# A change to a kernel

A Trainium2 kernel in raw Bass. Each change is traced through the code before it is run; then its result is given, and at the end why.

## The inputs

From the reference program:

~~~python
D_MODEL = 2048
BATCH = 1
SEQ = 256
DEPTH = 1
CHUNK = 64
EPS = 1e-6
GMLP_BLOCK = 128
GMLP_WIDTH = D_MODEL // 2
GMLP_GROUPS = 8
GMLP_GROUP_DIM = GMLP_WIDTH // GMLP_GROUPS
HEAD_DIM = 64
N_Q_HEADS = 16
N_KV_HEADS = 4
GQA_GROUP = N_Q_HEADS // N_KV_HEADS
WINDOW = 128
WINDOW_CHUNKS = WINDOW // CHUNK
Q_WIDTH = N_Q_HEADS * HEAD_DIM
KV_WIDTH = N_KV_HEADS * HEAD_DIM
N_BUCKETS = 32
MAX_DISTANCE = 128
D_FF = 4 * D_MODEL
CONV_WIDTH = 3
OFF_U = 0
OFF_V = OFF_U + GMLP_WIDTH
OFF_Q = OFF_V + GMLP_WIDTH
OFF_K = OFF_Q + Q_WIDTH
OFF_KV = OFF_K + KV_WIDTH
OFF_GA = OFF_KV + KV_WIDTH
OFF_GB = OFF_GA + D_MODEL
IN_COLS = OFF_GB + D_MODEL
kernel_name = "hybrid_gmlp_swa_sink_block"
_drawn_inputs = setup_inputs
def setup_inputs(seed: int = 0) -> dict:
    key = jax.random.key(seed)
    ks = jax.random.split(key, 20)
    f32 = jnp.float32
    nrm = lambda k, shp, sc: jax.random.normal(k, shp, f32) * sc
    return {
        "x": nrm(ks[0], (BATCH, SEQ, D_MODEL), 1.0),
        "ln_pre_mix": 1.0 + nrm(ks[1], (D_MODEL,), 0.05),
        "w_in": nrm(ks[2], (D_MODEL, IN_COLS), D_MODEL ** -0.5),
        "ln_v_g": 1.0 + nrm(ks[3], (GMLP_WIDTH,), 0.05),
        "ln_v_b": nrm(ks[4], (GMLP_WIDTH,), 0.02),
        "w_spatial": nrm(ks[5], (GMLP_GROUPS, GMLP_BLOCK, GMLP_BLOCK), GMLP_BLOCK ** -0.5),
        "b_spatial": 1.0 + nrm(ks[6], (GMLP_GROUPS, GMLP_BLOCK), 0.1),
        "rel_bias": nrm(ks[7], (N_BUCKETS, N_Q_HEADS), 0.2),
        "sinks": nrm(ks[8], (N_Q_HEADS,), 0.5),
        "w_a_out": nrm(ks[9], (GMLP_WIDTH, D_MODEL), GMLP_WIDTH ** -0.5),
        "w_b_out": nrm(ks[10], (Q_WIDTH, D_MODEL), Q_WIDTH ** -0.5),
        "w_o": nrm(ks[11], (D_MODEL, D_MODEL), D_MODEL ** -0.5),
        "ln_post_mix": 1.0 + nrm(ks[12], (D_MODEL,), 0.05),
        "ln_pre_ffn": 1.0 + nrm(ks[13], (D_MODEL,), 0.05),
        "w_up": nrm(ks[14], (D_MODEL, 2 * D_FF), D_MODEL ** -0.5),
        "conv_w": nrm(ks[15], (CONV_WIDTH, 2 * D_FF), CONV_WIDTH ** -0.5),
        "w_down": nrm(ks[16], (D_FF, D_MODEL), D_FF ** -0.5),
        "ln_post_ffn": 1.0 + nrm(ks[17], (D_MODEL,), 0.05),
    }
def setup_inputs(seed=0):
    import zlib
    import numpy as np
    out = dict(_drawn_inputs(seed))
    spreads = {}
    factors = {'ln_v_b': 5.617, 'sinks': 8.0}
    for name, (base, spread) in spreads.items():
        noise = np.random.default_rng([zlib.crc32(name.encode()), seed]).standard_normal(out[name].shape)
        drawn = base * np.exp(spread * noise) if base else spread * noise
        out[name] = __import__('jax').numpy.asarray(drawn.astype(out[name].dtype))
    for name, factor in factors.items():
        out[name] = (out[name] * factor).astype(out[name].dtype)
    return out
~~~

## The kernel

This version passes the check below. Parts that the changes do not touch are left out, as marked.

~~~python
import math
from contextlib import ExitStack
import concourse.bass as bass
from concourse import mybir
ALU = mybir.AluOpType
ACT = mybir.ActivationFunctionType
AX = mybir.AxisListType
F32 = mybir.dt.float32
F32R = mybir.dt.float32r
P = 128
S = 256
T = S // P
D = 2048
KD = D // P
# ... lines 15 to 30 left out
UNIT = 2048
HALF = UNIT // 2
RAW = 4
RING = 4
GC = 256
SW = 1024
STORED = FF // GC - 2
# ... lines 38 to 45 left out
N_WO = N_Y + 2 * 2 * D // GC
# ... lines 47 to 56 left out
def block_program(nc, x, x_t, pre_gains, w_in, ln_v_g, ln_v_b, w_spatial, b_spatial, rel_bias, sinks, w_a_out, w_b_out,
# ... lines 58 to 65 left out
    with ExitStack() as ctx:
        def sb(name, shape, dt=F32):
            return ctx.enter_context(nc.sbuf_tensor(name, shape, dt))
        def sem(name):
            return ctx.enter_context(nc.semaphore(name))
        raw = sb("raw", [P, RAW, UNIT])
        w_hi = sb("w_hi", [P, RING, HALF], F32R)
        w_lo_padded = sb("w_lo", [P, RING, HALF + P], F32R)
        w_lo = w_lo_padded[:, :, 0:HALF]
        w_lo_shifted = [w_lo_padded[:, slot, 2:2 + HALF] for slot in range(RING)]
        actT = sb("actT", [P, KD, 2, S], F32R)
# ... lines 77 to 140 left out
        forms = actT[:].rearrange("p k a s -> p (k a s)")
        B1, B2, BT, BLK = 0, 512, 1536, 512
        b_hi, b_lo = forms[:, 0:7 * BLK], forms[:, 7 * BLK:14 * BLK]
        s_hi, s_lo = forms[:, 7168:7680], forms[:, 7680:8192]
        a_hi, a_lo = a_parts[:, 0, :], a_parts[:, 1, :]
        pair_hi, pair_lo = b_hi[:, 0:2 * BLK], b_lo[:, 0:2 * BLK]
        b22_parts = ((b_hi[:, 2 * BLK:BT], b_lo[:, 2 * BLK:BT]), (forms[:, 14 * BLK:15 * BLK], forms[:, 15 * BLK:16 * BLK]))
# ... lines 148 to 157 left out
        def two(v):
            return v.rearrange("p (b c) -> p b c", b=2)
        def quarters(block):
            return block.rearrange("p (a b c) -> p a b c", a=2, b=2)
# ... lines 162 to 168 left out
        raw_landed = [sem(f"raw_landed{i}") for i in range(RAW)]
# ... lines 170 to 182 left out
        hi_ready = sem("hi_ready")
        lo_ready = sem("lo_ready")
        half_used = sem("half_used")
        copied = sem("copied")
        summed = sem("summed")
# ... lines 188 to 238 left out
        form_summed = sem("form_summed")
        form_hi = sem("form_hi")
        form_lo = sem("form_lo")
# ... lines 242 to 254 left out
        x_lo_landed = [sem(f"x_lo_landed{i}") for i in range(RING // 2)]
# ... lines 256 to 259 left out
        LAST_SQ, LAST_SUM = (22, 23), (24, 25)
# ... lines 261 to 267 left out
        SUMS, HALVES_HI = 7, 5
        class Sweep:
            def __init__(self, index, start, units, sevens, src, sums, s123, s4, p_bank, behind=None, block_sums=None):
                self.index, self.start, self.units, self.sevens = index, start, units, sevens
                self.src, self.sums, self.s123, self.s4, self.p_bank = src, sums, s123, s4, p_bank
                self.stored = FIRST[0] if index == 1 else 0
                self.block_sums = sums if block_sums is None else block_sums
                self.place = behind.place + 2 * (behind.units - len(behind.sevens)) if behind else 0
                self.ring_start = behind.ring_start if behind else start
                self.middle = range(sevens[0], sevens[-1] + 1)
                self.left = range(sevens[-1] + 1, units)
                self.done = (behind.done if behind else []) + [start + 2 * u + j + 1 for u in range(units)
                                                               if u not in sevens for j in range(2)]
                self.sevens_done = start + 2 * sevens[-1] + 2
        WO_SEVENS = (3, 5)
        wo_sweep = Sweep(0, N_WO, KD // 2, WO_SEVENS, gates, wo_sums, wo_s123, wo_s4, 0)
        down0 = Sweep(1, N_DOWN, FF // P // 2, DOWN_SEVENS[0], ffT, yn[0], None, None, 0)
        down1 = Sweep(2, N_DOWN + FF // P, FF // P // 2, DOWN_SEVENS[1], ffT, yn[1], None, None, 4, behind=down0, block_sums=sums1)
        FORMS = (0, len(WO_SEVENS), len(WO_SEVENS) + len(DOWN_SEVENS[0]))
        class Unit:
            def __init__(self, sweep, u):
                self.sweep = sweep
                self.k = 2 * u
                self.before = sweep.start + 2 * u
                self.slot = u % RAW
                self.landed = 16 * (self.before // 2 // RAW + 1)
                sevens = [x for x in sweep.sevens if x < u]
                self.forms = FORMS[sweep.index] + len(sevens)
                self.place = sweep.place + 2 * (u - len(sevens))
                self.freed = sweep.start + 2 * (sevens[-1] + 1 if sevens else 0)
                self.seven = u in sweep.sevens
                self.first = u == sweep.sevens[0]
                self.last = u == sweep.sevens[-1]
                self.early_sums = self.first or self.seven and u - 2 not in sweep.sevens
            def free_at(self, j):
                place = self.place + j
                return self.sweep.done[place - RING] if place >= RING else self.sweep.ring_start + place - RING + 1
        WO_SUMS, WO_HALVES, DOWN_SUMS, DOWN_HI, DOWN_LO = SUMS * FORMS[1], HALVES_HI * FORMS[1], 3, 4, 3
        class DownUnit(Unit):
# ... lines 307 to 312 stand in the diff
                used = [w.start + 2 * v + 2 for w in (down0, down1) for v in w.sevens]
                self.part_free = used[n - 2] if n > 1 else N_DOWN
                self.last_seven_done = used[n - 1] if n else N_DOWN
                self.pair = self.place % RING // 2
                before = [Unit(w, v) for w in (down0, down1)[:sweep.index] for v in range(w.stored, STORED)
                          if v not in w.sevens and (w is not sweep or v < u)]
                self.x_lo_at = 16 * (1 + sum(v.place % RING // 2 == self.pair for v in before))
        CONV = 6
        YS = 3
        def head_at(i):
            return i // REP * REP + i % 2 * 2 + i % REP // 2
        def att_base(kv, n):
            return kv * sum(ATT) + n * ATT[0]
        block = ctx.enter_context(nc.Block())
        @block.sync
        def _(sp):
            def load(m, slot, src):
                if not (isinstance(m, int) and m == 0):
                    sp.wait_ge(lo_ready, 8 * m + (2 * slot - 6))
                dst = raw[:, slot, :].rearrange("p (k c) -> p k c", k=src.shape[1])
                sp.dma_start(dst, src).then_inc(raw_landed[slot], 16)
            def load_x(i):
                k0, k1 = XPIECES[i]
# ... lines 336 to 343 left out
            for c in range(2):
                sp.dma_start(raw[:, 0, c * 512:(c + 1) * 512], w_in[:, 0, OFF_V + c * 512:OFF_V + (c + 1) * 512])\
                  .then_inc(first_half_landed[c], 16)
            load_x(1)
            for c, landed in enumerate((second_half_landed, raw_landed[0])):
                sp.dma_start(raw[:, 0, HALF + c * 512:HALF + (c + 1) * 512],
                             w_in[:, 1, OFF_V + c * 512:OFF_V + (c + 1) * 512]).then_inc(landed, 16)
            for k, landed in ((2, third_half_landed), (3, raw_landed[1])):
                load_x(k)
                sp.dma_start(raw[:, 1, k % 2 * HALF:(k % 2 + 1) * HALF], w_in[:, k, OFF_V:OFF_V + SW]).then_inc(landed, 16)
# ... lines 354 to 380 left out
            for s in range(RAW):
                sp.wait_ge(lo_ready, N_UP + 2 * s - 6)
                both = w_up[:, 4 * s:4 * s + 4, :].rearrange("p k (g c) -> p g k c", g=2)[:, :, :, 0:GC]
                sp.dma_start(raw[:, s, :].rearrange("p (g k c) -> p g k c", g=2, k=4), both).then_inc(raw_landed[s], 16)
# ... lines 385 to 395 left out
            def load_token_forms(unit):
                parts = token_forms[unit.k // 2, :, :]
                if unit.seven:
                    if unit.part_landed > 16:
                        sp.wait_ge(half_used, unit.part_free)
                    sp.dma_start(s_parts[:, unit.part, :].bitcast(F32), parts[:, P:12 * P]).then_inc(s_parts_landed[unit.part], 16)
# ... lines 402 to 405 left out
            for sweep in (down0, down1):
                for u in range(sweep.units):
                    unit = DownUnit(sweep, u)
                    sp.wait_ge(lo_ready, unit.before - 6)
                    sp.dma_start(raw[:, unit.slot, :].rearrange("p (k c) -> p k c", k=2),
                                 w_down[:, unit.k:unit.k + 2, (sweep.index - 1) * SW:sweep.index * SW])\
                      .then_inc(raw_landed[unit.slot], 16)
# ... lines 413 to 418 left out
            sp.wait_ge(lo_ready, down1.sevens_done)
# ... lines 420 to 442 left out
        def _(act):
            def split(m, h, fresh=False, free=None):
                if fresh and h == 2:
                    act.wait_ge(third_half_landed, 16)
                else:
                    act.wait_ge(raw_landed[h // 2], 16 * m + 16)
                if not fresh:
                    act.wait_ge(half_used, 8 * m + (h - RING + 1 if free is None else free))
                act.activation(w_hi[:, h % RING, :], raw[:, h // 2, h % 2 * HALF:(h % 2 + 1) * HALF], ACT.Copy)\
                   .then_inc(hi_ready, 1)
            def split_xs(m, h, src, free=None):
                act.wait_ge(half_used, 8 * m + (h - RING + 1 if free is None else free))
                act.activation(xs[:, 0, h % RING, :], src, ACT.Copy)
                split(m, h, free=free)
            def copy_out(g, bank, used):
                act.wait_ge(half_used, used)
                if not (isinstance(g, int) and g == 0):
                    act.wait_ge(summed, g)
# ... lines 461 to 466 left out
            def split_rows(which, before, quarter):
                for k in range(4 * quarter, 4 * quarter + 4):
                    act.wait_ge(tr_done, before + k + 1)
                    act.activation(actT[:, k, 0, :], ps[:, 4 + k % 4, 0:S], ACT.Copy, scale=gvec[:, which, k:k + 1])\
                       .then_inc(hi_split, 1)
            def split_early(m, h):
                act.wait_ge(raw_landed[h // 2], 16 * m + 16)
                act.activation(early_hi[h], raw[:, h // 2, h % 2 * HALF:(h % 2 + 1) * HALF], ACT.Copy).then_inc(hi_ready, 1)
            def split_first_rows(which, before, t):
                tokens = slice(t * P, (t + 1) * P)
                for k in range(4):
                    act.wait_ge(tr_done, before + 4 * t + k + 1)
# ... lines 479 to 482 left out
            def root(col, t, before):
                act.wait_ge(ms_done, before + t + 1)
# ... lines 485 to 491 left out
            for c, ready in enumerate((first_columns_ready, hi_ready)):
                act.wait_ge(first_half_landed[c], 16)
                act.activation(w_hi[:, 0, c * 512:(c + 1) * 512], raw[:, 0, c * 512:(c + 1) * 512], ACT.Copy).then_inc(ready, 1)
            for c, (landed, ready) in enumerate(((second_half_landed, first_columns_ready), (raw_landed[0], hi_ready))):
                act.wait_ge(landed, 16)
# ... lines 497 to 620 left out
            def y_turn(i, first=False):
                m = i + N_Y // 8
                g = 4 * i + G_Y
                for h in range(8):
# ... lines 625 to 642 left out
                    if h == (4 if first else 3):
                        if first:
                            act.wait_ge(scaled, G_Y)
                        for off in (0, KD):
                            part = gates[:, bass.ds(4 * i + off, 4), :]
                            act.activation(part, part, ACT.Sigmoid).then_inc(sig_done, 1)
# ... lines 649 to 652 left out
            y_turn(0, first=True)
            with act.Fori(1, (N_WO - N_Y) // 8) as i:
                y_turn(i)
            def round_given(unit):
                block = raw[:, unit.slot, :]
                act.wait_ge(raw_landed[unit.slot], unit.landed)
                act.wait_ge(half_used, unit.freed)
                act.activation(b_hi[:, B2:BT], block[:, 2 * BLK:4 * BLK], ACT.Copy).then_inc(form_hi, 1)
                act.activation(b_hi[:, B1:B2], block[:, 0:BLK], ACT.Copy).then_inc(form_hi, 1)
                act.activation(a_hi, given(unit), ACT.Copy).then_inc(form_hi, 1)
            def round_sums(unit):
                n = SUMS * unit.forms
                sums = unit.sweep.sums
                act.wait_ge(form_summed, n + 2)
                act.activation(b_hi[:, BT:BT + 2 * BLK], sums[:, 0, :], ACT.Copy).then_inc(form_hi, 1)
                act.wait_ge(form_summed, n + 6)
                act.activation(s_hi[:, 0:3 * P], unit.sweep.s123, ACT.Copy)
                act.activation(s_hi[:, 3 * P:4 * P], unit.sweep.s4, ACT.Copy).then_inc(form_hi, 1)
                act.wait_ge(form_summed, n + 7)
                act.activation(b_hi[:, BT + 2 * BLK:BT + 4 * BLK], sums[:, 1, :], ACT.Copy).then_inc(hi_ready, 2)
            def b_half(unit, j):
                slot = (unit.place + j) % RING
                act.wait_ge(half_used, unit.free_at(j))
# ... lines 676 to 687 stand in the diff
            def round_block_sums(unit):
                sums = unit.sweep.block_sums
                act.wait_ge(form_summed, unit.summed + 1)
                if unit.turn:
                    act.wait_ge(middle_products_done, unit.turn)
                act.activation(b_hi[:, BT:BT + 2 * BLK], sums[:, 0, :], ACT.Copy).then_inc(form_hi, 1)
                act.wait_ge(form_summed, unit.summed + 3)
                act.wait_ge(half_used, unit.last_seven_done)
                act.activation(b_hi[:, BT + 2 * BLK:BT + 4 * BLK], sums[:, 1, :], ACT.Copy).then_inc(hi_ready, 2)
            def middle(sweep, behind_first=None):
                for u in sweep.middle:
                    unit = Unit(sweep, u) if sweep is wo_sweep else DownUnit(sweep, u)
                    if unit.seven and sweep is wo_sweep:
# ... lines 701 to 712 stand in the diff
                act.activation(sweep.sums[:, 1, 0:BLK], ps[:, sweep.p_bank, :], ACT.Copy).then_inc(u_copied, 1)
            act.wait_ge(br_lo, 4)
            for t in range(T):
                act.dma_start(x2[:, t, :], x[t * P:(t + 1) * P, :]).then_inc(x2_landed[t], 16)
            act.dma_start(gain, ln_post_mix.partition_broadcast(P)).then_inc(small["gain"], 16)
            for h in range(2 * WO_SEVENS[0]):
                b_half(Unit(wo_sweep, h // 2), h % 2)
                if h == 1:
                    copy_out(G_UP - 2, 0, N_WO - 2)
                if h == 3:
                    copy_out(G_UP - 1, 2, N_WO)
            act.wait_ge(y_step, YS * D // GC)
            middle(wo_sweep)
            for h in range(wo_sweep.left[0] * 2, KD):
                if h == KD - 1:
                    copy_p1(wo_sweep)
                b_half(Unit(wo_sweep, h // 2), h % 2)
            for i in range(2):
                m = N_WO // 8 + 2 + i
                for h in range(8):
                    split_xs(m, h, gates[:, 8 * i + h, :])
                    if i == 0 and h == 3:
                        for t in range(T):
# ... lines 736 to 780 left out
            def up_turn(it, forms=True, first_forms=False):
                m = it + N_UP // 8
                for h in range(8):
                    split(m, h)
                    if forms and h == 2:
# ... lines 786 to 791 left out
            up_turn(1, forms=False)
# ... lines 793 to 838 left out
        def _(dve):
            def split(m, h, shifted=True):
                dve.wait_ge(hi_ready, 8 * m + (h + 1))
                lo = w_lo_shifted[h % RING] if shifted else w_lo[:, h % RING, :]
                dve.tensor_tensor(lo, raw[:, h // 2, h % 2 * HALF:(h % 2 + 1) * HALF],
                                  w_hi[:, h % RING, :].bitcast(F32), ALU.subtract).then_inc(lo_ready, 1)
            def split_xs(m, h, src):
                dve.wait_ge(hi_ready, 8 * m + (h + 1))
                dve.tensor_tensor(xs[:, 1, h % RING, :], src, xs[:, 0, h % RING, :].bitcast(F32), ALU.subtract)
                split(m, h, shifted=False)
            def add_out(g, bank, dst):
                dve.wait_ge(copied, g + 1)
                dve.tensor_tensor(dst, ps[:, bank:bank + 2, 0:S], lo_part, ALU.add).then_inc(summed, 1)
            def add_scaled(g, bank, dst):
                add_out(g, bank, dst)
                dve.wait_ge(summed, g + 1)
# ... lines 855 to 859 left out
            def recip(col, t, before):
                dve.wait_ge(rt_done, before + t + 1)
                dve.reciprocal(stat[:, RECIP + col + t:RECIP + col + t + 1], stat[:, ROOT + col + t:ROOT + col + t + 1])\
                   .then_inc(rs_done, 1)
                dve.wait_ge(rs_done, before + t + 1)
            def split_x(k):
# ... lines 866 to 869 left out
                dve.scalar_tensor_tensor(out=actT[:, k, 1, :], in0=xT[:, k, :], scalar=gvec[:, 0, k:k + 1],
                                         in1=actT[:, k, 0, :].bitcast(F32), op0=ALU.mult,
                                         op1=ALU.subtract).then_inc(lo_split, 1)
            def split_rows(which, before, quarter):
                for k in range(4 * quarter, 4 * quarter + 4):
                    dve.wait_ge(hi_split, before + k + 1)
                    dve.scalar_tensor_tensor(out=actT[:, k, 1, :], in0=ps[:, 4 + k % 4, 0:S],
                                             scalar=gvec[:, which, k:k + 1], in1=actT[:, k, 0, :].bitcast(F32),
                                             op0=ALU.mult, op1=ALU.subtract).then_inc(lo_split, 1)
            def split_early(m, h):
                dve.wait_ge(hi_ready, 8 * m + (h + 1))
                dve.tensor_tensor(early_lo[h], raw[:, h // 2, h % 2 * HALF:(h % 2 + 1) * HALF],
                                  early_hi[h].bitcast(F32), ALU.subtract).then_inc(lo_ready, 1)
            def split_first_rows(which, before, t):
                tokens = slice(t * P, (t + 1) * P)
                for k in range(4):
                    dve.wait_ge(hi_split, before + 4 * t + k + 1)
                    dve.scalar_tensor_tensor(out=actT[:, k, 1, tokens], in0=ps[:, 4 + k, tokens],
                                             scalar=gvec[:, which, k:k + 1], in1=actT[:, k, 0, tokens].bitcast(F32),
                                             op0=ALU.mult, op1=ALU.subtract).then_inc(lo_split, 1)
# ... lines 890 to 992 left out
            def gate_turn(kv, n, first=False):
# ... lines 994 to 1028 left out
                dve.tensor_tensor(sc, sc, spread(TOP), ALU.subtract).then_inc(att, 1)
                dve.tensor_tensor(soft[:, SHIFT, :], sink[:, heads], soft[:, TOP, :], ALU.subtract).then_inc(att, 1)
# ... lines 1031 to 1057 left out
            def branch(g, bank, c, which, is_out=False):
                done = YS * c
                if which == 0:
                    if not is_out:
                        add_out(g, bank, ysum)
                    dve.wait_ge(summed, g + 1)
                    dve.tensor_tensor(yprod, ysum, gates[:, bass.ds(2 * c, 2), :], ALU.mult).then_inc(y_step, 1)
                else:
                    dve.wait_ge(y_step, done + 1)
                    add_out(g, bank, ysum)
                    dve.wait_ge(summed, g + 1)
# ... lines 1069 to 1071 left out
            def y_turn(i, first=False):
                m = i + N_Y // 8
                g = 4 * i + G_Y
                for h in range(8):
                    if first and h in (1, 3):
                        for q in (h - 1, h):
                            dve.wait_ge(br_hi, q + 1)
                            src = uT[:, 4 * q:4 * q + 4, :] if q < 2 else qT[:, 4 * q - G8:4 * q - G8 + 4, :]
                            dve.tensor_tensor(actT[:, 4 * q:4 * q + 4, 1, :], src,
                                              actT[:, 4 * q:4 * q + 4, 0, :].bitcast(F32), ALU.subtract)\
# ... lines 1082 to 1103 left out
            def sweep_out(bank, t, dst, gains, ready, count):
                dve.wait_ge(ready, count)
                dve.tensor_tensor(two(dst), ps[:, bank + 2 * t:bank + 2 * t + 2, :], two(gains), ALU.mult)\
                   .then_inc(sw_out, 1)
            def sum_forms(unit, done):
                n = SUMS * unit.forms
                sweep = unit.sweep
                block = raw[:, unit.slot, :]
                t13, t2, t4 = two(sweep.sums[:, 0, :]), sweep.sums[:, 1, 0:BLK], sweep.sums[:, 1, BLK:2 * BLK]
                b21, b22 = block[:, 2 * BLK:3 * BLK], block[:, 3 * BLK:4 * BLK]
# ... lines 1114 to 1116 left out
                dve.wait_ge(lo_ready, done)
                dve.wait_ge(raw_landed[unit.slot], unit.landed)
                dve.tensor_tensor(s1, a21, a22, ALU.add).then_inc(form_summed, 1)
                dve.tensor_tensor(t13, quarters(block)[:, :, 1, :], quarters(block)[:, 0, :, :], ALU.subtract).then_inc(form_summed, 1)
                dve.wait_ge(form_summed, n + 1)
                dve.tensor_tensor(s2, s1, a11, ALU.subtract).then_inc(form_summed, 1)
                dve.tensor_tensor(s3, a11, a21, ALU.subtract).then_inc(form_summed, 1)
                dve.wait_ge(form_summed, n + 2)
                dve.tensor_tensor(t2, b22, sweep.sums[:, 0, 0:BLK], ALU.subtract).then_inc(form_summed, 1)
                dve.wait_ge(form_summed, n + 3)
                dve.tensor_tensor(sweep.s4, a12, s2, ALU.subtract).then_inc(form_summed, 1)
                dve.wait_ge(form_summed, n + 5)
                dve.tensor_tensor(t4, b21, t2, ALU.subtract).then_inc(form_summed, 1)
            def sum_blocks(unit, done):
                sums = unit.sweep.block_sums
                block = raw[:, unit.slot, :]
                t2, t4 = sums[:, 1, 0:BLK], sums[:, 1, BLK:2 * BLK]
                b21, b22 = block[:, 2 * BLK:3 * BLK], block[:, 3 * BLK:4 * BLK]
                dve.wait_ge(lo_ready, done)
                dve.wait_ge(raw_landed[unit.slot], unit.landed)
                dve.tensor_tensor(two(sums[:, 0, :]), quarters(block)[:, :, 1, :], quarters(block)[:, 0, :, :], ALU.subtract)\
                   .then_inc(form_summed, 1)
                dve.wait_ge(form_summed, unit.summed + 1)
                dve.tensor_tensor(t2, b22, sums[:, 0, 0:BLK], ALU.subtract).then_inc(form_summed, 1)
                dve.wait_ge(form_summed, unit.summed + 2)
                dve.tensor_tensor(t4, b21, t2, ALU.subtract).then_inc(form_summed, 1)
            def rest(lo, full, hi):
                return dve.tensor_tensor(lo, full, hi.bitcast(F32), ALU.subtract)
            def rest_of_given(unit):
                n = HALVES_HI * unit.forms
                dve.wait_ge(form_hi, n + 1)
                rest(b_lo[:, B2:BT], raw[:, unit.slot, 2 * BLK:4 * BLK], b_hi[:, B2:BT]).then_inc(form_lo, 1)
                dve.wait_ge(form_hi, n + 2)
                rest(b_lo[:, B1:B2], raw[:, unit.slot, 0:BLK], b_hi[:, B1:B2]).then_inc(form_lo, 1)
                dve.wait_ge(form_hi, n + 3)
                rest(a_lo, given(unit), a_hi).then_inc(form_lo, 1)
            def rest_of_sums(unit):
                n = HALVES_HI * unit.forms
                sweep = unit.sweep
                dve.wait_ge(form_hi, n + 4)
                rest(b_lo[:, BT:BT + 2 * BLK], sweep.sums[:, 0, :], b_hi[:, BT:BT + 2 * BLK]).then_inc(form_lo, 1)
                dve.wait_ge(form_hi, n + 5)
                rest(s_lo[:, 0:3 * P], sweep.s123, s_hi[:, 0:3 * P])
                rest(s_lo[:, 3 * P:4 * P], sweep.s4, s_hi[:, 3 * P:4 * P]).then_inc(form_lo, 1)
# ... lines 1161 to 1193 stand in the diff
                rest(xs[:, 1, slot, :], unit.sweep.src[:, unit.k + j, :], xs[:, 0, slot, :])
                rest(w_lo[:, slot, :], raw[:, unit.slot, j * HALF:(j + 1) * HALF], w_hi[:, slot, :]).then_inc(lo_ready, 1)
            def middle(sweep):
                for u in sweep.middle:
                    unit, after = Unit(sweep, u), Unit(sweep, u + 1)
                    if unit.seven:
                        if not unit.early_sums:
                            sum_forms(unit, unit.before)
                        rest_of_given(unit)
                        rest_of_sums(unit)
                    else:
                        if after.early_sums:
                            sum_forms(after, unit.before)
                        b_half(unit, 0)
                        b_half(unit, 1)
            def sum_products(sweep):
                u, n = sweep.sums, 4 * sweep.index
                p5, p6, p7 = (ps[:, sweep.p_bank + q, :] for q in (1, 2, 3))
                dve.wait_ge(u_copied, sweep.index + 1)
                dve.tensor_tensor(u[:, 1, BLK:SW], p6, u[:, 1, 0:BLK], ALU.add).then_inc(u_summed, 1)
                dve.wait_ge(u_summed, n + 1)
                dve.tensor_tensor(u[:, 0, 0:BLK], p7, u[:, 1, BLK:SW], ALU.add).then_inc(u_summed, 1)
                dve.tensor_tensor(u[:, 1, BLK:SW], p5, u[:, 1, BLK:SW], ALU.add).then_inc(u_summed, 1)
                dve.wait_ge(u_summed, n + 2)
                dve.tensor_tensor(u[:, 0, BLK:SW], p5, u[:, 0, 0:BLK], ALU.add).then_inc(u_summed, 1)
            def add_sums(sweep, used):
                dve.wait_ge(half_used, used)
                dve.wait_ge(u_summed, 4 * sweep.index + 4)
                for t in range(T):
                    part = two(sweep.sums[:, t, :])
                    dve.tensor_tensor(part, ps[:, 4 + 2 * t:6 + 2 * t, :], part, ALU.add).then_inc(c_summed, 1)
            for h in range(2 * WO_SEVENS[0]):
                unit = Unit(wo_sweep, h // 2)
                if h == 2 * WO_SEVENS[0] - 1:
                    sum_forms(Unit(wo_sweep, WO_SEVENS[0]), unit.before + 1)
                b_half(unit, h % 2)
# ... lines 1230 to 1234 left out
            middle(wo_sweep)
            for h in range(wo_sweep.left[0] * 2, KD):
                if h == KD - 1:
                    sum_products(wo_sweep)
                b_half(Unit(wo_sweep, h // 2), h % 2)
            for i in range(2):
                m = N_WO // 8 + 2 + i
                for h in range(8):
                    split_xs(m, h, gates[:, 8 * i + h, :])
                    if i == 0 and h == 3:
                        add_sums(wo_sweep, 8 * m)
# ... lines 1246 to 1251 left out
            def residual(piece, t, parts=1):
# ... lines 1253 to 1258 left out
                for c0 in range(piece * XC, (piece + 1) * XC, width):
                    part = x1[:, t, c0:c0 + width]
                    dve.scalar_tensor_tensor(out=part, in0=part,
# ... lines 1262 to 1267 left out
            def first_columns_mean(sweep_col, i, sq_count, tot_count):
                dve.wait_ge(sq_done, sq_count)
                part = stat[:, LAST_SUM[i]:LAST_SUM[i] + 1]
                dve.tensor_tensor(part, stat[:, sweep_col + 1:sweep_col + 2], stat[:, sweep_col + T + 1:sweep_col + T + 2],
                                  ALU.add).then_inc(tot_done, 1)
                dve.wait_ge(tot_done, tot_count)
                dve.tensor_scalar(part, part, 1.0 / D, EPS, ALU.mult, ALU.add).then_inc(tot_done, 1)
# ... lines 1275 to 1318 left out
            def conv(g, local, it, src, dst, tile0):
                done = CONV * local
                dve.wait_ge(summed, g + 1)
# ... lines 1322 to 1358 left out
            def sum_tokens(it):
# ... lines 1360 to 1366 left out
                dve.tensor_tensor(s3, a11, a21, ALU.subtract).then_inc(tokens_summed, 1)
                dve.wait_ge(tokens_summed, 4 * it - 7)
                dve.tensor_tensor(s2, s1, a11, ALU.subtract).then_inc(tokens_summed, 1)
                dve.wait_ge(tokens_summed, 4 * it - 5)
                dve.tensor_tensor(s4, a12, s2, ALU.subtract).then_inc(tokens_summed, 1)
            def rest_of_tokens(it):
                dve.wait_ge(tokens_hi, 2 * it - 2)
                dve.tensor_tensor(st_x_lo, ffT[:, bass.ds(2 * it - 4, 2), :], st_x_hi.bitcast(F32), ALU.subtract)
                dve.tensor_tensor(st_s_lo, token_sums[:], st_s_hi.bitcast(F32), ALU.subtract).then_inc(tokens_lo, 1)
# ... lines 1376 to 1394 left out
            def rest_of_u():
                for t in range(T):
                    dve.wait_ge(u_rounded, t + 1)
                    dve.tensor_tensor(u_lo[:, t * SW:(t + 1) * SW], yn[1][:, t, :],
                                      u_hi[:, t * SW:(t + 1) * SW].bitcast(F32), ALU.subtract).then_inc(u_rest, 1)
# ... lines 1400 to 1434 left out
            def result(t, sweep, outs, c0=0, c1=SW):
                dve.wait_ge(sw_out, outs)
                part = x1[:, t, sweep * SW + c0:sweep * SW + c1]
# ... lines 1438 to 1456 left out
        def _(pe):
# ... lines 1458 to 1463 left out
            def half_a(m, h, k0, bank, rows_before):
                early = h < EARLY
                hi, lo = (early_hi[h], early_lo[h]) if early else (w_hi[:, h % RING, :], w_lo[:, h % RING, :])
                pe.wait_ge(hi_ready, 8 * m + (h + 1))
# ... lines 1468 to 1472 left out
                pe.wait_ge(lo_ready, 8 * m + (h + 1))
# ... lines 1474 to 1478 left out
            def wide_of_tile(m, h, t, columns, bank, rows_before):
                tokens = slice(t * P, (t + 1) * P)
                pe.wait_ge(hi_ready, 8 * m + (h + 1))
# ... lines 1482 to 1491 left out
            def narrow_early(m, h, columns, bank):
                pe.wait_ge(lo_ready, 8 * m + (h + 1))
# ... lines 1494 to 1498 left out
            def pair_a(m, h0, k0, k_first, k_last, bank, lo_first=False, branch_lo=False, wide_next=False):
                def run_hi(signal):
                    for h in (h0, h0 + 1):
                        pe.wait_ge(hi_ready, 8 * m + (h + 1))
# ... lines 1503 to 1511 left out
                def run_lo(signal):
                    for h in (h0, h0 + 1):
                        pe.wait_ge(lo_ready, 8 * m + (h + 1))
# ... lines 1515 to 1531 left out
            def half_b(ready, slot, bank, first, last):
                x_hi, x_lo = xs[:, 0, slot, :], xs[:, 1, slot, :]
                pe.wait_ge(lo_ready, ready)
# ... lines 1535 to 1543 left out
            def last_halves(m, between=None, products=None):
                def tile(t, h, columns):
                    tokens = slice(t * P, (t + 1) * P)
                    slot = h % RING
# ... lines 1548 to 1552 left out
                for h in range(4, 8):
                    if products and h == 7:
                        products()
                    pe.wait_ge(lo_ready, 8 * m + (h + 1))
# ... lines 1557 to 1565 left out
            def half_v(k):
                slot = k % RING
# ... lines 1568 to 1571 left out
                else:
                    pe.wait_ge(lo_split, k + 1)
                    pe.wait_ge(hi_ready, k + 1)
                for xpart, wpart in ((x_hi, w_hi), (x_lo, w_hi), (x_hi, w_lo)):
                    if wpart is w_lo:
                        pe.wait_ge(lo_ready, k + 1)
                    elif k < 2 and xpart is x_lo:
                        pe.wait_ge(lo_split, k + 1)
                    for c in range(2):
                        if k < 2 and c == 1 and xpart is x_hi and wpart is w_hi:
                            pe.wait_ge(hi_ready, k + 1)
# ... lines 1583 to 1588 left out
            def bank_free(g):
                if not (isinstance(g, int) and g < 2):
                    pe.wait_ge(summed, g - 1)
# ... lines 1592 to 1677 left out
            for kv in range(HKV):
                for n in range(T):
                    j = 2 * kv + n
                    after = {5: lambda: gate_and_probs(kv, n)}
                    if n == 0:
                        after[1] = lambda: scores_and_values(kv)
                    elif kv == HKV - 1:
                        after[7] = lambda: values(kv)
                    group_turn(j + N_GATE // 8, 2 * j + G_GATE, after)
# ... lines 1687 to 1694 left out
            def b_turn(m, bank, halves, first=False, last=False):
                for h in halves:
                    half_b(8 * m + (h + 1), h % RING, bank, first and h == 0, last and h == 7)
            def seven_products(unit):
                p_bank, c_bank = unit.sweep.p_bank, 4 - unit.sweep.p_bank
                down = unit.sweep is not wo_sweep
                given_hi, given_lo, sums_hi, sums_lo = a_hi, a_lo, s_hi, s_lo
                if down:
                    given_hi = a_parts[:, unit.part, :]
                    parts = s_parts[:, unit.part, :]
                    given_lo, sums_hi, sums_lo = parts[:, 0:3 * P], parts[:, 3 * P:7 * P], parts[:, 7 * P:11 * P]
                def a_given(q):
                    return given_hi[:, q * P:(q + 1) * P], given_lo[:, q * P:(q + 1) * P]
                def a_sum(q):
                    return sums_hi[:, q * P:(q + 1) * P], sums_lo[:, q * P:(q + 1) * P]
                def b(at):
                    return b_hi[:, at:at + BLK], b_lo[:, at:at + BLK]
                def together(products):
                    for x_part, y_part in ((0, 0), (0, 1), (1, 0)):
                        for x, y, bank, alone in products:
                            ins = pe.matmul(ps[:, bank, :], x[x_part], y[y_part],
                                            start=(unit.first and alone and x_part + y_part == 0),
                                            stop=(unit.last and alone and x_part == 1))
                    return ins
                p1 = (a_given(0), b(B1), p_bank, True)
                p2 = (a_given(2), b(B2), c_bank + 2, False)
                p3 = (a_sum(3), b22_parts[unit.part] if down else b(B2 + BLK), c_bank + 3, False)
                p4 = (a_given(1), b(BT + 3 * BLK), c_bank, False)
                p5 = (a_sum(0), b(BT), p_bank + 1, True)
                p6 = (a_sum(1), b(BT + 2 * BLK), p_bank + 2, True)
                p7 = (a_sum(2), b(BT + BLK), p_bank + 3, True)
                if down:
                    pe.wait_ge(form_hi, unit.hi + 3)
                    pe.wait_ge(s_parts_landed[unit.part], unit.part_landed)
                pe.wait_ge(form_lo, unit.lo + 1 if down else HALVES_HI * unit.forms + 3)
                firsts = together((p1, p2))
                if down:
                    firsts.then_inc(first_products_done, 1)
                pe.wait_ge(form_lo, unit.lo + 3 if down else HALVES_HI * unit.forms + 5)
                middles = together((p3, p5, p7))
                if down:
                    middles.then_inc(middle_products_done, 1)
                pe.wait_ge(lo_ready, unit.before + 2)
                together((p4, p6)).then_inc(half_used, 2)
            def ordinary(unit, j, first=False, last=False):
                if unit.sweep is not wo_sweep and unit.stored and j == 0:
                    pe.wait_ge(x_lo_landed[unit.pair], unit.x_lo_at)
                half_b(unit.before + j + 1, (unit.place + j) % RING, 4 - unit.sweep.p_bank, first, last)
            def middle(sweep):
                for u in sweep.middle:
                    unit = Unit(sweep, u) if sweep is wo_sweep else DownUnit(sweep, u)
                    if unit.seven:
                        seven_products(unit)
                    else:
                        ordinary(unit, 0)
                        ordinary(unit, 1)
            for h in range(2 * WO_SEVENS[0]):
                ordinary(Unit(wo_sweep, h // 2), h % 2, first=h == 0)
            pe.wait_ge(summed, G_UP)
            middle(wo_sweep)
            for h in range(wo_sweep.left[0] * 2, KD):
                ordinary(Unit(wo_sweep, h // 2), h % 2, last=h == KD - 1)
# ... lines 1757 to 1791 left out
            for place in range(2, 8):
                half_a(m, place, place // 2 * 4, place % 2 * 2, KD + 4)
                if place in (2, 4):
                    turn_rows(place // 2 + 1)
# ... lines 1796 to 1798 left out
            def add_products():
                pe.wait_ge(u_rest, T)
                for part in (u_hi, u_lo):
                    for bank in range(4):
                        pe.matmul(ps[:, bank, :], ident_r, part[:, bank * BLK:(bank + 1) * BLK], start=False, stop=False)
            for h in range(2 * FIRST[0]):
                ordinary(DownUnit(down0, h // 2), h % 2, first=h == 0)
            pe.wait_ge(summed, G_END)
            middle(down0)
            for h in range(down0.left[0] * 2, FF // P):
                ordinary(DownUnit(down0, h // 2), h % 2, last=h == FF // P - 1)
            pe.wait_ge(u_summed, 8)
            for h in range(2 * FIRST[1]):
                ordinary(DownUnit(down1, h // 2), h % 2, first=h == 0)
            pe.wait_ge(c_summed, 2 * T)
            middle(down1)
# ... lines 1815 to 1852 left out
~~~

## The check

Each version is built for the chip and then run in the instruction-level simulator with its race detector on. The run must end, and the outputs must be finite and agree with the reference within bounds. A version can fail by a data race, a semaphore race, a deadlock, NaN or inf, wrong values, a read of memory that it has not written, or a refusal by the build. The simulator fills memory that was never written with NaN and refuses most reads of bytes that still belong to an earlier tile.

## Change 1, to the kernel above

~~~diff
--- before.py
+++ after.py
@@ -307,6 +307,8 @@
             def __init__(self, sweep, u):
                 super().__init__(sweep, u)
                 self.stored = sweep.stored <= u < STORED
+                self.second = self.seven and u - 1 in sweep.sevens and u + 1 in sweep.middle and u + 1 not in sweep.sevens
+                self.behind_second = not self.seven and u in sweep.middle and u - 1 in sweep.sevens and u - 2 in sweep.sevens
                 n = self.forms - FORMS[1]
                 self.summed, self.hi, self.lo = WO_SUMS + DOWN_SUMS * n, WO_HALVES + DOWN_HI * n, WO_HALVES + DOWN_LO * n
                 self.turn, self.part, self.part_landed = n, n % 2, 16 * (n // 2 + 1)
@@ -676,12 +678,14 @@
                 act.activation(xs[:, 0, slot, :], unit.sweep.src[:, unit.k + j, :], ACT.Copy)
                 act.wait_ge(raw_landed[unit.slot], unit.landed)
                 act.activation(w_hi[:, slot, :], raw[:, unit.slot, j * HALF:(j + 1) * HALF], ACT.Copy).then_inc(hi_ready, 1)
-            def round_given_blocks(unit):
+            def round_given_blocks(unit, between=None):
                 block = raw[:, unit.slot, :]
                 act.wait_ge(raw_landed[unit.slot], unit.landed)
                 act.wait_ge(half_used, unit.part_free)
                 act.activation(b22_parts[unit.part][0], block[:, 3 * BLK:4 * BLK], ACT.Copy).then_inc(form_hi, 1)
                 act.activation(a_parts[:, unit.part, :], given(unit), ACT.Copy).then_inc(form_hi, 1)
+                if between:
+                    between()
                 if unit.turn:
                     act.wait_ge(first_products_done, unit.turn)
                 act.activation(two(pair_hi), quarters(block)[:, :, 0, :], ACT.Copy).then_inc(form_hi, 1)
@@ -701,12 +705,14 @@
                         round_given(unit)
                         round_sums(unit)
                     elif unit.seven:
-                        round_given_blocks(unit)
+                        after = DownUnit(sweep, u + 1)
+                        round_given_blocks(unit, between=(lambda: b_half(after, 0)) if unit.second else None)
                         round_block_sums(unit)
                         if unit.first and behind_first:
                             behind_first()
                     else:
-                        b_half(unit, 0)
+                        if sweep is wo_sweep or not unit.behind_second:
+                            b_half(unit, 0)
                         b_half(unit, 1)
             def copy_p1(sweep):
                 act.wait_ge(half_used, sweep.sevens_done)
@@ -1161,33 +1167,72 @@
                 dve.wait_ge(hi_ready, unit.before + 2)
                 rest(b_lo[:, BT + 2 * BLK:BT + 4 * BLK], sweep.sums[:, 1, :], b_hi[:, BT + 2 * BLK:BT + 4 * BLK])\
                     .then_inc(lo_ready, 2)
-            def rest_of_given_blocks(unit):
-                block = raw[:, unit.slot, :]
-                dve.wait_ge(form_hi, unit.hi + 3)
-                rest(two(pair_lo), quarters(block)[:, :, 0, :], two(pair_hi)).then_inc(form_lo, 1)
-                rest(b22_parts[unit.part][1], block[:, 3 * BLK:4 * BLK], b22_parts[unit.part][0]).then_inc(form_lo, 1)
-            def rest_of_block_sums(unit):
-                sums = unit.sweep.block_sums
-                dve.wait_ge(form_hi, unit.hi + 4)
-                rest(b_lo[:, BT:BT + 2 * BLK], sums[:, 0, :], b_hi[:, BT:BT + 2 * BLK]).then_inc(form_lo, 1)
-                dve.wait_ge(hi_ready, unit.before + 2)
-                rest(b_lo[:, BT + 2 * BLK:BT + 4 * BLK], sums[:, 1, :], b_hi[:, BT + 2 * BLK:BT + 4 * BLK])\
-                    .then_inc(lo_ready, 2)
+            def stored_half(unit, j):
+                slot = (unit.place + j) % RING
+                dve.wait_ge(hi_ready, unit.before + j + 1)
+                rest(w_lo[:, slot, :], raw[:, unit.slot, j * HALF:(j + 1) * HALF], w_hi[:, slot, :]).then_inc(lo_ready, 1)
             def stored_unit(unit):
                 for j in range(2):
-                    slot = (unit.place + j) % RING
-                    dve.wait_ge(hi_ready, unit.before + j + 1)
-                    rest(w_lo[:, slot, :], raw[:, unit.slot, j * HALF:(j + 1) * HALF], w_hi[:, slot, :]).then_inc(lo_ready, 1)
+                    stored_half(unit, j)
+            def half_behind_second(unit, seven):
+                slot = unit.place % RING
+                dve.wait_ge(hi_ready, seven.before + 1)
+                rest(w_lo[:, slot, :], raw[:, unit.slot, 0:HALF], w_hi[:, slot, :]).then_inc(lo_ready, 1)
+            def block_differences(unit, previous):
+                block = raw[:, unit.slot, :]
+                dve.wait_ge(form_lo, previous.lo + 3)
+                dve.wait_ge(raw_landed[unit.slot], unit.landed)
+                dve.tensor_tensor(two(unit.sweep.block_sums[:, 0, :]), quarters(block)[:, :, 1, :], quarters(block)[:, 0, :, :],
+                                  ALU.subtract).then_inc(form_summed, 1)
+            def second_difference(unit, previous):
+                sums = unit.sweep.block_sums
+                dve.wait_ge(form_summed, unit.summed + 1)
+                dve.wait_ge(lo_ready, previous.before + 2 + previous.second)
+                dve.tensor_tensor(sums[:, 1, 0:BLK], raw[:, unit.slot, 3 * BLK:4 * BLK], sums[:, 0, 0:BLK], ALU.subtract)\
+                   .then_inc(form_summed, 1)
+            def rest_of_second_block(unit):
+                dve.wait_ge(form_hi, unit.hi + 1)
+                rest(b22_parts[unit.part][1], raw[:, unit.slot, 3 * BLK:4 * BLK], b22_parts[unit.part][0]).then_inc(form_lo, 1)
+            def last_difference(unit):
+                sums = unit.sweep.block_sums
+                dve.wait_ge(form_summed, unit.summed + 2)
+                dve.tensor_tensor(sums[:, 1, BLK:2 * BLK], raw[:, unit.slot, 2 * BLK:3 * BLK], sums[:, 1, 0:BLK], ALU.subtract)\
+                   .then_inc(form_summed, 1)
+            def rest_of_pair(unit):
+                dve.wait_ge(form_hi, unit.hi + 3)
+                rest(two(pair_lo), quarters(raw[:, unit.slot, :])[:, :, 0, :], two(pair_hi)).then_inc(form_lo, 1)
+            def rest_of_first_sums(unit):
+                dve.wait_ge(form_hi, unit.hi + 4)
+                rest(b_lo[:, BT:BT + 2 * BLK], unit.sweep.block_sums[:, 0, :], b_hi[:, BT:BT + 2 * BLK]).then_inc(form_lo, 1)
+            def rest_of_second_sums(unit):
+                dve.wait_ge(hi_ready, unit.before + 2)
+                rest(b_lo[:, BT + 2 * BLK:BT + 4 * BLK], unit.sweep.block_sums[:, 1, :], b_hi[:, BT + 2 * BLK:BT + 4 * BLK])\
+                    .then_inc(lo_ready, 2)
             def down_middle(sweep):
+                previous = None
                 for u in sweep.middle:
-                    unit = DownUnit(sweep, u)
-                    if not unit.seven:
-                        stored_unit(unit)
+                    unit, after = DownUnit(sweep, u), DownUnit(sweep, u + 1)
+                    if unit.seven:
+                        if unit.first:
+                            rest_of_second_block(unit)
+                        else:
+                            second_difference(unit, previous)
+                            rest_of_second_block(unit)
+                            last_difference(unit)
+                        rest_of_pair(unit)
+                        rest_of_first_sums(unit)
+                        if after.seven:
+                            block_differences(after, unit)
+                        if unit.second:
+                            half_behind_second(after, unit)
+                        rest_of_second_sums(unit)
+                        previous = unit
                     else:
-                        if not unit.first:
-                            sum_blocks(unit, unit.before)
-                        rest_of_given_blocks(unit)
-                        rest_of_block_sums(unit)
+                        if not unit.behind_second:
+                            stored_half(unit, 0)
+                        if after.seven:
+                            block_differences(after, previous)
+                        stored_half(unit, 1)
             def b_half(unit, j):
                 slot = (unit.place + j) % RING
                 dve.wait_ge(hi_ready, unit.before + j + 1)
~~~

### Trace

1. The diff, in order.
 - DownUnit gains `second` (a seven behind a seven, followed by an ordinary unit in the middle) and `behind_second` (that ordinary unit).
 - ACT `round_given_blocks` gains `between`, placed after the `b22_parts` and `a_parts` copies and before `first_products_done`. It touches xs, w_hi and hi_ready.
 - ACT `middle` passes `b_half(after, 0)` as `between` and skips it later for `behind_second`.
 - DVE: `rest_of_given_blocks` and `rest_of_block_sums` are replaced by smaller functions. They touch block_sums, b_lo, b22_parts, w_lo, form_summed, form_lo and lo_ready. `down_middle` is reordered.
 - No hunk touches PE or SP.

2. Hunk 1, names. `u + 1 in sweep.middle` keeps `second` false on the last middle unit. `DownUnit(sweep, u + 1)` just past the middle has n equal to the count of sevens so far, and `used[n - 1]` exists because `used` lists the sevens of both sweeps. No index error follows.

3. ACT counts on hi_ready. Take a seven with before = B that is `second`; the ordinary unit behind it has before = B+2. ACT increments +1 for the ordinary's half 0 (B+1), then +2 for the second sums (B+3), then +1 for half 1 (B+4). DVE `half_behind_second` waits `seven.before + 1` = B+1, which only the early half can bring. `rest_of_second_sums` waits B+2; from B+1 the value goes straight to B+3, so only the sums' copy satisfies it. `stored_half(unit, 1)` waits B+2+1+1 = B+4. These close.

4. lo_ready in the same stretch goes B+1, B+3, B+4. PE `seven_products` waits `unit.before + 2` = B+2, first met at B+3. PE `ordinary(after, 0)` waits B+3, by when w_lo of half 0 was written at B+1. SP reloads the seven's raw slot at `unit.before - 6` of the unit four later, B+8-6 = B+2, again met only at B+3, after all DVE reads of that block. ACT's reads of it came before hi_ready B+3, which DVE waited for.

5. Can the early ACT half block? `b_half` waits half_used at `free_at(0)`, that is `done[place - RING]`, the done count of an ordinary half two ordinary units back. PE reaches that without needing anything of the present seven. The raw load of the ordinary unit waits lo_ready B+2-6 = B-4, already past. There is no cycle.

6. form_hi on ACT. With H = unit.hi: b22 brings H+1, a_parts H+2, pair_hi H+3, first sums H+4. `between` adds none. DVE `rest_of_second_block` waits H+1, `rest_of_pair` H+3, `rest_of_first_sums` H+4. Each matches its writer.

7. form_summed. For a non-first seven: `block_differences` +1, `second_difference` +2, `last_difference` +3, all on DVE. ACT waits `unit.summed + 1` and `+ 3`, as before. The first seven's differences were already made outside `down_middle` in the old code (`if not unit.first`); those calls are in left-out lines, but `sum_blocks` is still defined.

8. Reuse of block_sums. `block_differences` overwrites sums[:, 0] behind `form_lo, previous.lo + 3`. With the new order that is reached after `rest_of_first_sums`, which waited for ACT's copy H+4. So both readers of sums[:, 0] are done. The DVE reading of sums[:, 0] by an earlier `second_difference` precedes this through form_summed. For sums[:, 1], `second_difference` waits `previous.before + 2 + previous.second`: B+2 after a plain seven, B+3 after a `second` one. Both come only from `rest_of_second_sums`, which itself waited for ACT. This closes.

9. form_lo, with L = unit.lo. The old DVE code gave
 `rest(two(pair_lo), ...)` → L+1, `rest(b22_parts[unit.part][1], ...)` → L+2, sums → L+3.
 The new `down_middle` calls, for the first seven, `rest_of_second_block(unit)`, then `rest_of_pair(unit)`, then `rest_of_first_sums(unit)`. That gives b22 low → L+1, pair_lo → L+2, sums → L+3. The total is still 3, so DOWN_LO = 3 holds, but the first two meanings have swapped. For later sevens the order is the same: b22 before pair.

10. Who consumes L+1? PE, unchanged:
 `pe.wait_ge(form_hi, unit.hi + 3)`
 `pe.wait_ge(form_lo, unit.lo + 1 if down else ...)`
 `firsts = together((p1, p2))`.
 p1 uses `b(B1)` and p2 uses `b(B2)`, so columns 0:512 and 512:1024 of b_hi and b_lo. `pair_lo = b_lo[:, 0:2 * BLK]` is exactly columns 0:1024. These matmuls therefore read pair_lo, at parts (0, 1) of `together`.

11. Numbers for the first seven of down0: n = 0, H = 5*2 = 10, L = 10. ACT brings form_hi to 11; DVE writes b22 low and brings form_lo to 11. ACT copies pair_hi and brings form_hi to 13. PE now has form_hi ≥ 13 and form_lo ≥ 11 and, once the parts have landed, starts p1 and p2. DVE's `rest_of_pair` waits for that same form_hi 13, then writes b_lo[:, 0:1024] and only on completion brings form_lo to 12. The write and the matmul read have one common predecessor and no edge between them.

12. Could another PE wait order them? `s_parts_landed` comes from an SP DMA gated by half_used, with no DVE step of this unit in it. An earlier `lo_ready` wait on PE concerns earlier halves; `lo_ready, unit.before + 2` comes only after the firsts and middles. `form_lo, unit.lo + 3` also comes after firsts. Nothing orders the pair write before p1.

13. The same holds for a later seven. There b22 low can be made long before the pair, because `rest_of_second_block` needs only H+1 and `last_difference` stands between. After a `second` seven's `between`, the gap before pair_hi grows further. PE's waits (H+3, L+1 and the parts landed) do not cover the pair, so it can read b_lo of the previous seven or a half-written one. ACT's `first_products_done` wait protects the previous reader of the pair, not this one.

14. The remaining consumers: p3 reads b22 low after L+3, p5 and p7 read b_lo[BT:] after L+3, p4 and p6 wait lo_ready. Those hold. Semaphore increments on form_lo all come from DVE in a chain, so the fault is not two increments competing for a wait; the wait simply names the wrong product.

15. Weighing. Steps 3 to 8 leave the counts, slots and progress intact. Steps 9 to 11 show DVE's write of b_lo[:, 0:1024] and PE's p1/p2 read unordered for every down seven, starting with the first. The race detector should meet that before wrong outputs can be compared; the stale values would be finite, so wrong values are the runner-up. The forecast is a data race on pair_lo.

Verdict before the run: it fails with a data race (chance of passing: 3 in 100).

### Result

The version failed with a data race.

~~~text
RaceCondition: Single-core race (core 0)
READ(actT) without proper synchronization with prior op WRITE(actT) which is DVE instruction #1523, but this READ is only synchronized with DVE instructions through #1522.
Prior Instruction I-3906 : DVE TensorTensor wait:S[form_hi]>=13 out=[dt.float32r@actT_set+3584:[[8192, 128], [1, 1024]]] in=[dt.float32@raw_set+6144:[[8192, 128], [1024, 2], [1, 512]], dt.float32@actT_set:[[8192, 128], [1, 1024]]] op=AluOpType.subtract  update:S[form_lo]++1
Current Instruction I-8162 :  PE Matmult out=[dt.float32@ps_set:[[4096, 128], [1, 512]]] in=[dt.float32r@actT_set+3584:[[8192, 128], [1, 512]], dt.float32r@a_parts_set:[[768, 128], [1, 128]]] start_tensor_calc=False stop_tensor_calc=False tile_size=(128, 128) tile_position=(0, 0) 
~~~

## Trying a fix

Steps 9 to 11 found this fault: I-3906, the DVE `rest_of_pair` write behind `form_hi` 13, is instruction #1523. I-8162, a PE `firsts` matmul, is ordered only through #1522. PE must wait for `unit.lo + 2`; this keeps the new DVE order.

~~~diff
--- before.py
+++ after.py
@@ -1772,5 +1772,5 @@
                     pe.wait_ge(form_hi, unit.hi + 3)
                     pe.wait_ge(s_parts_landed[unit.part], unit.part_landed)
-                pe.wait_ge(form_lo, unit.lo + 1 if down else HALVES_HI * unit.forms + 3)
+                pe.wait_ge(form_lo, unit.lo + 2 if down else HALVES_HI * unit.forms + 3)
                 firsts = together((p1, p2))
                 if down:
~~~

Count L+2 comes from `rest_of_pair`, so p1 and p2 follow the whole write of `pair_lo`; p3 still waits for L+3. The total per unit stays 3. DVE reaches the pair on products of earlier sevens only, so the later wait closes no cycle. The remaining risk is a second fault in the early half or the left-out lines that prepare the first sums; the printed counts make it small. Chance of passing: 90 in 100.

The patched version passed the check.

The run confirms the cure in the simulator; the patched version was not run on a chip. The count also covers the `b22_parts` remainder, which p1 and p2 do not read; no part of the change is given up. The forecast's "on products of earlier sevens only" is false: in a `second` seven, ACT's early `b_half` stands before `pair_hi` and waits `half_used` at `free_at(0)`, set by an ordinary half. PE runs that half before this seven, so there is still no cycle.

## Why change 1 failed

The rule, from the code, is that a counting wait names a product only by its place in the producer's order. Before the change `rest(two(pair_lo), ...)` came first, so the wait for `unit.lo + 1` covered the pair. A chip would be harmed: the Trainium skill's architecture page says that the engines run in parallel and that unsynced access to the same memory is a real hazard, so the matmul could take stale `b_lo`.

The trace in hindsight. The forecast was right, and steps 9 to 11 decided it.

Step 12 is too wide in its words "an SP DMA gated by half_used": for the first two down sevens the load has no `half_used` wait of its own. That wait stands under `if unit.part_landed > 16`, and with n = 0 or 1 `part_landed` is 16, so the load skips it. The conclusion stands.

Step 7 rested on left-out lines for the first seven's block differences. The pass of the patched version settles the doubts of steps 3 to 8 for the simulator only. Step 13's stale `b_lo` for later sevens was not run separately; the same repaired line covers it.

To carry over. When a change reorders instructions that increment one counting semaphore, recount for every consumer which product its wait value now stands for, even if the total per unit is unchanged.
